# A change to a kernel

A Trainium2 kernel in Tile for eight cores. Each change is traced through the code before it is run; then its result is given, and at the end why.

## The inputs

From the reference program:

~~~python
D_MODEL = 1024
BATCH = 1
SEQ = 1024
DEPTH = 1
MIX_WIDTH = D_MODEL
RET_HEADS = 4
RET_DK = MIX_WIDTH // (2 * RET_HEADS)
RET_DV = MIX_WIDTH // (2 * RET_HEADS)
RET_WIDTH = RET_HEADS * RET_DV
RET_CHUNK = 128
DIFF_HEADS = 4
DIFF_DQK = MIX_WIDTH // (4 * DIFF_HEADS)
DIFF_DV = 2 * DIFF_DQK
DIFF_WIDTH = DIFF_HEADS * DIFF_DV
Q_BLOCK = 128
IN_SPLITS = [RET_HEADS * RET_DK, RET_HEADS * RET_DK, RET_WIDTH, RET_WIDTH,
             DIFF_HEADS * 2 * DIFF_DQK, DIFF_HEADS * 2 * DIFF_DQK, DIFF_WIDTH]
IN_COLS = sum(IN_SPLITS)
IN_OFFSETS = [int(o) for o in np.cumsum(IN_SPLITS)[:-1]]
PEER_HEADS = 8
PEER_TOPK = 16
N_KEYS = 128
N_EXPERTS = N_KEYS * N_KEYS
PEER_DQ = 256
PEER_TOKEN_BLOCK = 128
RMS_EPS = 1e-6
NEG_INF = -1e30
kernel_name = "hybrid_retnet_diffattn_peer"
_drawn_inputs = setup_float32
def setup_float32(seed: int = 0) -> dict:
    key = jax.random.key(0)
    ks = jax.random.split(key, 13)
    f = jnp.float32
    x = jax.random.normal(ks[0], (BATCH, SEQ, D_MODEL), f)
    norm_mix_g = 1.0 + 0.02 * jax.random.normal(ks[1], (DEPTH, D_MODEL), f)
    w_in = jax.random.normal(ks[2], (DEPTH, D_MODEL, IN_COLS), f) * D_MODEL ** -0.5
    diff_lambda = 0.1 * jax.random.normal(ks[3], (DEPTH, 4, DIFF_DQK), f)
    diff_subln_g = 1.0 + 0.02 * jax.random.normal(ks[4], (DEPTH, DIFF_DV), f)
    w_out = jax.random.normal(ks[5], (DEPTH, MIX_WIDTH, D_MODEL), f) * MIX_WIDTH ** -0.5
    norm_ffn_g = 1.0 + 0.02 * jax.random.normal(ks[6], (DEPTH, D_MODEL), f)
    peer_wq = jax.random.normal(ks[7], (DEPTH, D_MODEL, PEER_HEADS * PEER_DQ), f) * D_MODEL ** -0.5
    peer_subkeys = jax.random.normal(ks[8], (DEPTH, PEER_HEADS, 2, N_KEYS, PEER_DQ // 2), f) * (PEER_DQ // 2) ** -0.5
    peer_u = jax.random.normal(ks[9], (DEPTH, N_EXPERTS, D_MODEL), f) * D_MODEL ** -0.5
    peer_v = jax.random.normal(ks[10], (DEPTH, N_EXPERTS, D_MODEL), f) * PEER_TOPK ** -0.5
    final_norm_g = 1.0 + 0.02 * jax.random.normal(ks[11], (D_MODEL,), f)
    return {"x": x, "norm_mix_g": norm_mix_g, "w_in": w_in, "diff_lambda": diff_lambda,
            "diff_subln_g": diff_subln_g, "w_out": w_out, "norm_ffn_g": norm_ffn_g,
            "peer_wq": peer_wq, "peer_subkeys": peer_subkeys, "peer_u": peer_u,
            "peer_v": peer_v, "final_norm_g": final_norm_g}
def setup_float32(seed=0):
    import zlib
    import numpy as np
    out = dict(_drawn_inputs(seed))
    spreads = {}
    factors = {'diff_lambda': 7.069, 'diff_subln_g': 4.006, 'norm_ffn_g': 9.808, 'final_norm_g': 8.041}
    for name, (base, spread) in spreads.items():
        noise = np.random.default_rng([zlib.crc32(name.encode()), seed]).standard_normal(out[name].shape)
        drawn = base * np.exp(spread * noise) if base else spread * noise
        out[name] = __import__('jax').numpy.asarray(drawn.astype(out[name].dtype))
    for name, factor in factors.items():
        out[name] = (out[name] * factor).astype(out[name].dtype)
    return out
def setup_inputs():
    return {k: jnp.asarray(v).astype(jnp.bfloat16) for k, v in setup_float32(0).items()}
~~~

## The kernel

This version passes the check below. Parts that the changes do not touch are left out, as marked.

~~~python
from contextlib import ExitStack
import numpy as np
import ml_dtypes
# ... lines 4 to 9 stand in the diff
U16 = mybir.dt.uint16
OP = mybir.AluOpType
AF = mybir.ActivationFunctionType
AX = mybir.AxisListType
GROUPS = [list(range(8))]
SEG = [16 // (a + 1) for a in range(16)]
START = np.cumsum([0] + SEG)[:16]
NCAND = sum(SEG)
BIGNEG = -3.0e38
def input_shard_spec():
    return {}
# ... lines 21 to 41 stand in the diff
    iota16 = np.broadcast_to(np.arange(16)[:, None], (16, 16))
# ... lines 43 to 49 stand in the diff
        idf=np.eye(128).astype(np.float16),
        idb=np.eye(128).astype(ml_dtypes.bfloat16),
        iotax=np.broadcast_to(np.arange(128)[None, :, None], (128, 128, 16)).astype(np.float16),
        dec=np.broadcast_to(dec[None], (128, dec.size)).astype(np.float16),
    )
def kernel(tc, ins, outs):
    nc = tc.nc
    tab = {k: nc.inline_tensor(np.ascontiguousarray(v), name="tab_" + k) for k, v in _tables().items()}
    x, w_in, w_out, wq = ins["x"], ins["w_in"], ins["w_out"], ins["peer_wq"]
    out = outs[0]
    ET = mybir.EngineType
    spid = nc.sync.snap(nc.sync.partition_id())
    spar = nc.sync.snap(spid % 2)
    apid = nc.scalar.snap(nc.scalar.partition_id())
    ahead = nc.scalar.snap(apid // 2)
    V, S, G, T = nc.vector, nc.scalar, nc.gpsimd, nc.tensor
    K = 1024
    def xchg(dst, src, stream, rearrange=None, repeat=None):
        with tc.collective(replica_groups=GROUPS, shared_outs=[dst], sems=1, stream=stream) as cc:
            (recv,) = cc.sems
            inc = cc.remote_dma_broadcast_einops(dst, src, remote_sem=recv, rearrange=rearrange, repeat=repeat)
            cc.wait_inc(recv, inc, acquire=[dst])
    with ExitStack() as es:
        cst = es.enter_context(tc.sbuf_pool(name="cst", bufs=1))
        big = es.enter_context(tc.sbuf_pool(name="big", bufs=1))
        sm = es.enter_context(tc.sbuf_pool(name="sm", bufs=3))
        psA = es.enter_context(tc.psum_pool(name="psA", bufs=2))
        psB = es.enter_context(tc.psum_pool(name="psB", bufs=4))
        def bt(shape, dt, off, name):
            return big.tile(shape, dt, offset=int(off), name=name)
        def pa(shape, dt, name):
            return psA.tile(shape, dt, name=name, tag="a")
        def pb(shape, dt, name):
            return psB.tile(shape, dt, name=name, tag="b")
        idf = cst.tile([128, 128], F16, name="idf")
# ... lines 85 to 133 stand in the diff
        nc.sync.dma_start(out=gsub[:], in_=ins["diff_subln_g"][0:1, :].to_broadcast([128, 128]))
        nc.sync.dma_start(out=gffn[:], in_=ins["norm_ffn_g"][0].rearrange("(k p) -> p k", p=128), allow_slow_non_contiguous=True)
        gmf = cst.tile([128, 8], F32, name="gmf")
# ... lines 137 to 290 stand in the diff
            for kt in range(8):
                T.transpose(pt[:, kt, :], un[e1][:, kt * 128:(kt + 1) * 128], idb[:])
            if e1 % 2:
                S.activation(out=uT[e1][:], in_=pt[:], func=AF.Copy)
# ... lines 295 to 311 stand in the diff
        dl4 = dl[:].rearrange("p (a b) d -> p a b d", b=2)
        V.tensor_tensor(out=lp[:], in0=dl4[:, :, 0, :], in1=dl4[:, :, 1, :], op=OP.mult)
        V.tensor_reduce(out=lsum[:], in_=lp[:], axis=AX.X, op=OP.add)
        S.activation(out=lex[:], in_=lsum[:], func=AF.Exp)
        V.scalar_tensor_tensor(out=nlam[:], in0=lex[:, 1:2], scalar=-0.2, in1=lex[:, 0:1], op0=OP.add, op1=OP.subtract)
# ... lines 317 to 344 stand in the diff
            nc.sync.dma_start(out=wqs[:, kt, :], in_=wq[0, kt * 128:(kt + 1) * 128, :])
        vt = [bt([128, 1024], BF, 2 * K * e, f"v{e}") for e in range(16)]
        def load_v(e1):
            nc.sync.dma_start(out=vt[e1][:], in_=ins["peer_v"][0][bass.ds(spid * 2048 + e1 * 128, 128), :])
        for e1 in range(4):
            load_v(e1)
        gfin = bt([128, 1024], BF, 178 * K, "gfin")
        nc.sync.dma_start(out=gfin[:], in_=ins["final_norm_g"][:].rearrange("(o d) -> o d", o=1).to_broadcast([128, 1024]))
        selt = cst.tile([128, 128], F16, name="selt")
        nc.sync.dma_start(out=selt[:], in_=tab["sel"][:, :])
        xchg(yrecv[:], ysend[:], "y", rearrange="R p S k m -> S p k R m")
        def skpose():
            for q in range(2):
                pt = pb([128, 8, 128], BF, "pu")
                for kt in range(8):
# ... lines 360 to 375 stand in the diff
            sx = sm.tile([128, 1], F32, name="sx")
            rx = sm.tile([128, 1], F32, name="rx")
            jx = bt([128, 1024], F16, 150 * K, "jx")
            S.activation(out=jx[:], in_=x2[:], func=AF.Square, accum_out=sx[:])
            V.tensor_scalar(out=rx[:], in0=sx[:], scalar1=1.0 / 1024, scalar2=1e-6, op0=OP.mult, op1=OP.add)
            pow_rstd(rx[:], 128)
            xs2 = bt([128, 1024], F16, 148 * K, "xs2")
            xnT = cst.tile([128, 8, 128], F16, name="xnT")
            pt = [pb([128, 4, 128], F16, "pxn") for _ in range(2)]
            for q in range(2):
                V.tensor_scalar(out=xs2[:, q * 512:(q + 1) * 512], in0=x2[:, q * 512:(q + 1) * 512], scalar1=rx[:], scalar2=None, op0=OP.mult)
                for kt in range(4):
                    T.transpose(pt[q][:, kt, :], xs2[:, (4 * q + kt) * 128:(4 * q + kt + 1) * 128], idf[:])
            for q in range(2):
                V.tensor_tensor(out=xnT[:, 4 * q:4 * q + 4, :], in0=pt[q][:], in1=gff[:, 4 * q:4 * q + 4].unsqueeze(2).to_broadcast([128, 4, 128]), op=OP.mult)
            x2h = bt([128, 1024], F16, 176 * K, "x2h")
            S.activation(out=x2h[:], in_=x2[:], func=AF.Copy)
            xall = bt([128, 8, 8, 128], F16, 96 * K, "xall")
            xchg(xall[:], xnT[:], "x", repeat="R p k t -> S p R k t")
            qT = bt([128, 16, 128], F16, 160 * K, "qT")
            Sc = bt([128, 16, 128], F32, 152 * K, "Sc")
            def q_mm(g):
                ps = pb([128, 4, 128], F32, "pq")
                for j in range(4):
                    hs = g * 4 + j
                    for kt in range(8):
                        T.matmul(ps[:, j, :], wqs[:, kt, hs * 128:(hs + 1) * 128], xnT[:, kt, :], start=kt == 0, stop=kt == 7)
                V.tensor_copy(out=qT[:, g * 4:g * 4 + 4, :], in_=ps[:])
            def s_mm(g):
                ps2 = pb([128, 4, 128], F32, "pq")
                for j in range(4):
                    hs = g * 4 + j
                    T.matmul(ps2[:, j, :], qT[:, hs, :], skT[:, hs, :], start=True, stop=True)
                S.activation(out=Sc[:, g * 4:g * 4 + 4, :], in_=ps2[:], func=AF.Copy)
            q_mm(0)
            for g in range(1, 4):
                q_mm(g)
                s_mm(g - 1)
            dec = bt([128, 736], F16, 183 * K - 384, "dec")
            nc.sync.dma_start(out=dec[:], in_=tab["dec"][:, :])
            iotax = bt([128, 128, 16], F16, 183 * K + 1536 - 384, "iotax")
            nc.sync.dma_start(out=iotax[:], in_=tab["iotax"][:, :, :])
            vals = bt([128, 16, 16], F32, 180 * K, "vals")
            idxs = cst.tile([128, 16, 16], U16, name="idxs")
            cand = bt([128, 8, NCAND], F32, 181 * K, "cand")
            ctop = cst.tile([128, 8, 16], F32, name="ctop")
            cpos = cst.tile([128, 8, 16], U16, name="cpos")
            W3 = cst.tile([128, 3, 8, 16], F16, name="W3")
            WT = cst.tile([128, 3, 128], F16, name="WT")
            def topk():
                for hs in range(16):
                    S2 = sm.tile([128, 128], F32, name="S2", bufs=2)
                    V.max(out=vals[:, hs, 0:8], in_=Sc[:, hs, :])
                    V.match_replace(out=S2[:], in_to_replace=vals[:, hs, 0:8], in_values=Sc[:, hs, :], imm_value=BIGNEG)
                    V.max(out=vals[:, hs, 8:16], in_=S2[:])
                    V.max_index(out=idxs[:, hs, 0:8], in_max=vals[:, hs, 0:8], in_values=Sc[:, hs, :])
                    V.max_index(out=idxs[:, hs, 8:16], in_max=vals[:, hs, 8:16], in_values=S2[:])
                idf16 = sm.tile([128, 16, 16], F16, name="idf16", bufs=1)
# ... lines 434 to 436 left out
                for (a0, a1) in ((0, 1), (1, 2), (2, 3), (3, 4), (4, 5), (5, 8), (8, 16)):
                    n, na = SEG[a0], a1 - a0
                    o = int(START[a0])
                    V.tensor_tensor(
                        out=cand[:, :, o:o + n * na].rearrange("p h (a n) -> p h a n", a=na),
                        in0=vh[:, :, 0, a0:a1].unsqueeze(3).to_broadcast([128, 8, na, n]),
                        in1=vh[:, :, 1, 0:n].unsqueeze(2).to_broadcast([128, 8, na, n]),
                        op=OP.add)
                for h in range(8):
                    c2 = sm.tile([128, NCAND], F32, name="c2", bufs=2)
# ... lines 447 to 451 left out
                ce = sm.tile([128, 8, 16], F32, name="ce", bufs=1)
                V.tensor_tensor(out=ce[:], in0=ctop[:], in1=ctop[:, :, 0:1].to_broadcast([128, 8, 16]), op=OP.subtract)
                S.activation(out=ce[:], in_=ce[:], func=AF.Exp)
                csum = sm.tile([128, 8], F32, name="csum", bufs=1)
                V.tensor_reduce(out=csum[:], in_=ce[:], axis=AX.X, op=OP.add)
                crec = sm.tile([128, 8], F32, name="crec", bufs=1)
                V.reciprocal(out=crec[:], in_=csum[:])
                V.tensor_tensor(out=W3[:, 0, :, :], in0=ce[:], in1=crec[:].unsqueeze(2).to_broadcast([128, 8, 16]), op=OP.mult)
                pf = sm.tile([128, 8, 16], F16, name="pf", bufs=1)
                V.tensor_copy(out=pf[:], in_=cpos[:])
                d1 = sm.tile([128, 8, 15], F16, name="d1", bufs=1)
# ... lines 463 to 468 left out
                bsum = sm.tile([128, 8, 16], F16, name="bsum", bufs=1)
                isum = sm.tile([128, 8, 16], F16, name="isum", bufs=1)
                def b4(ap, n):
                    return ap.unsqueeze(1).to_broadcast([128, 8, n, 16])
                with nc.allow_low_precision("small exact integers"):
                    V.tensor_tensor(out=ge[:, :, 0:15, :], in0=pf[:].unsqueeze(2).to_broadcast([128, 8, 15, 16]), in1=b4(startx, 15), op=OP.is_ge)
                    V.tensor_tensor(out=tmp[:, :, 0:15, :], in0=ge[:, :, 0:15, :], in1=b4(dstartx, 15), op=OP.mult)
                    V.tensor_reduce(out=bsum[:], in_=tmp[:, :, 0:15, :].rearrange("p h a k -> p h k a"), axis=AX.X, op=OP.add)
                    V.tensor_tensor(out=bsum[:], in0=pf[:], in1=bsum[:], op=OP.subtract)
                    V.tensor_tensor(out=tmp[:, :, 0:15, :], in0=ge[:, :, 0:15, :], in1=d1[:].unsqueeze(3).to_broadcast([128, 8, 15, 16]), op=OP.mult)
                    V.tensor_reduce(out=isum[:], in_=tmp[:, :, 0:15, :].rearrange("p h a k -> p h k a"), axis=AX.X, op=OP.add)
                    V.tensor_tensor(out=W3[:, 1, :, :], in0=isum[:], in1=ih[:, :, 0, 0:1].to_broadcast([128, 8, 16]), op=OP.add)
                    V.tensor_tensor(out=ge[:], in0=bsum[:].unsqueeze(2).to_broadcast([128, 8, 16, 16]), in1=b4(iota16, 16), op=OP.is_equal)
                    V.tensor_tensor(out=tmp[:], in0=ge[:], in1=ih[:, :, 1, :].unsqueeze(3).to_broadcast([128, 8, 16, 16]), op=OP.mult)
                    V.tensor_reduce(out=W3[:, 2, :, :], in_=tmp[:].rearrange("p h a k -> p h k a"), axis=AX.X, op=OP.add)
            def wpose():
                ptw = pb([128, 3, 128], F16, "ptw")
                for q in range(3):
                    T.transpose(ptw[:, q, :], W3[:, q, :, :].rearrange("p h k -> p (h k)"), idf[:])
                V.tensor_copy(out=WT[:], in_=ptw[:])
            act = bt([128, 8, 16, 128], F16, 112 * K, "act")
            def u_mm(e1):
                for hf in range(2):
                    ps = pb([128, 512], F32, "pact")
                    for kt in range(8):
                        T.matmul(ps[:], uT[e1][:, kt, :], xall[:, :, kt, hf * 64:(hf + 1) * 64], start=kt == 0, stop=kt == 7)
                    S.activation(
                        out=act[:, 4 * hf:4 * hf + 4, e1, :].rearrange("p i (r t) -> p i r t", t=16),
                        in_=ps[:].rearrange("p (r i t) -> p i r t", r=8, i=4), func=AF.Gelu)
                if e1 + 4 < 16:
                    load_v(e1 + 4)
            gdst = [bt([128, 8, 16, 16], F16, (40 + 4 * i) * K, f"gdst{i}") for i in range(8)]
            orecv = [bt([128, 1024], F16, (144 + 2 * i) * K, f"orecv{i}") for i in range(8)]
            frecv = [bt([128, 1024], BF, (160 + 2 * i) * K, f"frecv{i}") for i in range(8)]
# ... lines 503 to 505 left out
            def g_mm(i):
                tsl = slice(16 * i, 16 * i + 16)
                def bc(q):
                    return WT[:, q, tsl].unsqueeze(1).to_broadcast([128, 128, 16])
                A, B = oh[0][i % 2], oh[1][i % 2]
                V.tensor_tensor(out=A[:], in0=iotax[:], in1=bc(1), op=OP.is_equal)
                V.tensor_tensor(out=A[:], in0=A[:], in1=bc(0), op=OP.mult)
# ... lines 513 to 515 left out
                for tq in range(4):
                    pg = pb([128, 4, 128], F32, "pg")
                    for tt in range(4):
                        T.matmul(pg[:, tt, :], B[:, :, tq * 4 + tt], A[:, :, tq * 4 + tt], start=True, stop=True)
                    S.activation(out=gsv[:, :, tq * 4:tq * 4 + 4], in_=pg[:].rearrange("p t e -> p e t"), func=AF.Copy)
                cc = cc_[0]
                inc = cc.remote_dma_broadcast_einops(gdst[i][:], gs[i][:], remote_sem=cc.sems[i], rearrange="R p S e t -> S p R e t")
                cc.wait_inc(cc.sems[i], inc, acquire=[gdst[i][:]])
            def v_mm(i):
                for eh in range(2):
                    av = act[:, i, eh * 8:eh * 8 + 8, :].rearrange("p e (r t) -> p e r t", t=16)
                    V.tensor_tensor(out=av, in0=av, in1=gdst[i][:, :, eh * 8:eh * 8 + 8, :].rearrange("p r e t -> p e r t"), op=OP.mult)
                po = pa([128, 1024], F32, "pv")
                for e1 in range(16):
                    for hf in range(2):
                        T.matmul(po[:, hf * 512:(hf + 1) * 512], act[:, i, e1, :], vt[e1][:, hf * 512:(hf + 1) * 512], start=e1 == 0, stop=e1 == 15)
                os_ = bt([128, 1024], F16, (96 + 2 * (i % 2)) * K, f"os{i}")
                S.activation(out=os_[:, 0:512], in_=po[:, 0:512], func=AF.Copy)
                V.tensor_copy(out=os_[:, 512:1024], in_=po[:, 512:1024])
                cc = cc_[0]
                inc = cc.remote_dma_broadcast_einops(orecv[i][:], os_[:], remote_sem=cc.sems[8 + i], rearrange="R (S a) c -> S (R a) c")
                cc.wait_inc(cc.sems[8 + i], inc, acquire=[orecv[i][:]])
            def r_mm(i):
                pf_ = pa([128, 1024], F32, "pfin")
                for hf in range(2):
                    c = slice(hf * 512, hf * 512 + 512)
                    T.matmul(pf_[:, c], selt[:], orecv[i][:, c], start=True, stop=True)
                P0 = 32 * (i // 2)
                rows = slice(P0, P0 + 32)
                ft = bt([128, 1024], F32, 100 * K, f"ft{i}")
                V.tensor_tensor(out=ft[rows, :], in0=pf_[rows, :], in1=x2h[rows, :], op=OP.add)
                sf = sm.tile([128, 1], F32, name="sf", bufs=2)
                jf = bt([128, 1024], F16, 104 * K, f"jf{i}")
                S.activation(out=jf[rows, :], in_=ft[rows, :], func=AF.Square, accum_out=sf[rows, :])
                rf = sm.tile([128, 1], F32, name="rf", bufs=2)
                V.tensor_scalar(out=rf[rows, :], in0=sf[rows, :], scalar1=1.0 / 1024, scalar2=1e-6, op0=OP.mult, op1=OP.add)
                G.tensor_tensor(out=rf[rows, :], in0=rf[rows, :], in1=negh[rows, 0:1], op=OP.pow)
                fs = bt([128, 1024], BF, (106 + 2 * (i % 2)) * K, f"fs{i}")
                V.scalar_tensor_tensor(out=fs[rows, :], in0=ft[rows, :], scalar=rf[rows, :], in1=gfin[rows, :], op0=OP.mult, op1=OP.mult)
                cc = cc_[0]
                inc = cc.remote_dma_broadcast_einops(frecv[i][:], fs[16 * i:16 * i + 16, :], remote_sem=cc.sems[16 + i], repeat="R a c -> S (R a) c")
                cc.wait_inc(cc.sems[16 + i], inc, acquire=[frecv[i][:]])
# ... lines 558 to 561 left out
            for e1 in range(1, 11):
                u_mm(e1)
# ... lines 564 to 566 left out
            with tc.collective(replica_groups=GROUPS, shared_outs=outs_, sems=24, stream="m") as cc:
                cc_[0] = cc
                for e1 in range(12, 16):
# ... lines 570 to 578 left out
~~~

## The check

Each version is built for the chip and then run in the instruction-level simulator with its race detector on. The run must end, and the outputs must be finite and agree with the reference within bounds. A version can fail by a data race, a semaphore race, a deadlock, NaN or inf, wrong values, a read of memory that it has not written, or a refusal by the build. The simulator fills memory that was never written with NaN and refuses most reads of bytes that still belong to an earlier tile. Tile gives a tile its slot at its first write; tiles of one tag take their slots in the order in which the code first writes them, while other ready work may be reordered; a deadlock over slots is found when the kernel is built.

## Change 1, to the kernel above

~~~diff
--- before.py
+++ after.py
@@ -4,6 +4,7 @@
 import concourse.bass as bass
 import concourse.tile as tile
 from concourse import mybir
+from concourse.replica_groups import get_hbm_peer
 F32 = mybir.dt.float32
 F16 = mybir.dt.float16
 BF = mybir.dt.bfloat16
@@ -21,21 +22,23 @@
 def _tables():
     r = np.arange(128)
     m = np.arange(128)
-    dmask = np.zeros((8, 128, 8, 128), np.float64)
-    causal = np.zeros((8, 128, 256), np.float32)
-    kpos = np.zeros((8, 1, 1024), np.float64)
+    dmask = np.zeros((8, 128, 2, 4, 128), np.float64)
+    causal = np.zeros((8, 128, 2, 128), np.float32)
+    causT = np.zeros((8, 128, 2, 128), np.float32)
+    kpos = np.zeros((8, 2, 1, 512), np.float64)
     for c in range(8):
         h, p = c // 2, c % 2
         lg = np.log1p(-(2.0 ** (-5.0 - h)))
+        slope = 2.0 ** (-8.0 * (h + 1) / 4)
         koff = [128 * (r // 64) + 64 * (p if u == 0 else 1 - p) + r % 64 for u in range(2)]
         qoff = 128 * (m // 64) + 64 * p + m % 64
-        for d in range(8):
-            dist = 256 * (d // 2) + qoff[None, :] - koff[d % 2][:, None]
-            dmask[c, :, (3 - d // 2) * 2 + d % 2, :] = np.where(dist >= 0, np.exp(lg * np.maximum(dist, 0)), 0.0) * 128.0 ** -0.5
-        k2 = np.concatenate(koff)
-        causal[c] = np.where(qoff[:, None] >= k2[None, :], 0.0, -1e30)
-        slope = 2.0 ** (-8.0 * (h + 1) / 4)
-        kpos[c, 0] = slope * (256 * np.arange(4)[:, None] + k2[None, :]).reshape(-1)
+        for u in range(2):
+            for d in range(4):
+                dist = 256 * d + qoff[None, :] - koff[u][:, None]
+                dmask[c, :, u, 3 - d, :] = np.where(dist >= 0, np.exp(lg * np.maximum(dist, 0)), 0.0) * 128.0 ** -0.5
+            causal[c, :, u, :] = np.where(qoff[:, None] >= koff[u][None, :], 0.0, -1e30)
+            causT[c, :, u, :] = causal[c, :, u, :].T
+            kpos[c, u, 0] = slope * (256 * np.arange(4)[:, None] + koff[u][None, :]).reshape(-1)
     sel = (np.arange(128)[:, None] % 16 == np.arange(128)[None, :] % 16)
     startx = np.broadcast_to(START[1:, None], (15, 16))
     dstartx = np.broadcast_to(np.diff(START)[:, None], (15, 16))
@@ -43,7 +46,7 @@
     dec = np.concatenate([startx.reshape(-1), dstartx.reshape(-1), iota16.reshape(-1)])
     return dict(
         dmask=dmask.astype(np.float16),
-        causal=causal.astype(ml_dtypes.bfloat16),
+        causal=np.stack([causal, causT], 2).astype(ml_dtypes.bfloat16),
         kpos=kpos.astype(np.float16),
         sel=sel.astype(np.float16),
         ones=np.ones((128, 128), np.float16),
@@ -85,49 +88,57 @@
         idb = cst.tile([128, 128], BF, name="idb")
         gmix = cst.tile([128, 8], BF, name="gmix")
         gffn = cst.tile([128, 8], BF, name="gffn")
-        xt = [bt([128, 2, 1024], BF, (96 + 4 * q) * K, f"x{q}") for q in range(4)]
+        xt = [bt([128, 2, 1024], BF, (96 + 4 * q) * K, f"x{q}") for q in range(2)]
         xv = x[0].rearrange("(i e two r) d -> e two r i d", e=2, two=2, r=64)
         def load_x(hf):
-            for u in range(2):
-                hh = spar if u == 0 else 1 - spar
-                for e in range(2):
-                    nc.sync.dma_start(
-                        out=xt[2 * hf + u][64 * e:64 * e + 64, :, :],
-                        in_=xv[e, bass.ds(hh, 1), :, 2 * hf:2 * hf + 2, :].rearrange("o r i d -> (o r) i d"))
-        win = [bt([128, 8, 128], BF, (112 + 2 * s) * K, f"win{s}") for s in range(7)]
+            for e in range(2):
+                nc.sync.dma_start(
+                    out=xt[hf][64 * e:64 * e + 64, :, :],
+                    in_=xv[e, bass.ds(spar, 1), :, 2 * hf:2 * hf + 2, :].rearrange("o r i d -> (o r) i d"))
+        win = {s: bt([128, 8, 128], BF, (112 + 2 * z) * K, f"win{s}") for z, s in enumerate((1, 5, 0, 4))}
+        wvg = bt([128, 8, 3, 128], BF, 120 * K, "wvg")
         wv = w_in[0].rearrange("(k p) (s h c) -> s p k h c", p=128, s=7, h=4)
-        def load_w(s):
-            nc.scalar.dma_start(out=win[s][:], in_=wv[s, :, :, bass.ds(ahead, 1), :].rearrange("p k o c -> p k (o c)"))
+        def load_w(s, dst):
+            nc.scalar.dma_start(out=dst, in_=wv[s, :, :, bass.ds(ahead, 1), :].rearrange("p k o c -> p k (o c)"))
         nc.sync.dma_start(out=idb[:], in_=tab["idb"][:, :])
         load_x(0)
+        load_x(1)
         nc.scalar.dma_start(out=gmix[:], in_=ins["norm_mix_g"][0].rearrange("(k p) -> p k", p=128), allow_slow_non_contiguous=True)
         for s in (1, 5, 0, 4):
-            load_w(s)
+            load_w(s, win[s][:])
+        for z, s in enumerate((2, 6, 3)):
+            load_w(s, wvg[:, :, z, :])
         nc.sync.dma_start(out=idf[:], in_=tab["idf"][:, :])
-        load_x(1)
-        for s in (2, 6, 3):
-            load_w(s)
         ones = cst.tile([128, 128], F16, name="ones")
         nc.sync.dma_start(out=ones[:], in_=tab["ones"][:, :])
-        kA = bt([128, 1024], F16, 129 * K, "kA")
-        kB = bt([128, 1024], F16, 131 * K, "kB")
+        kA = [bt([128, 512], F16, (129 + 2 * u) * K, f"kA{u}") for u in range(2)]
+        kB = [bt([128, 512], F16, (130 + 2 * u) * K, f"kB{u}") for u in range(2)]
         qA = bt([128, 512], F16, 133 * K, "qA")
         qB = bt([128, 512], F16, 134 * K, "qB")
-        G.memset(kA[64:128, :], 0.0)
-        G.memset(kB[0:64, :], 0.0)
-        G.memset(qA[64:128, :], 0.0)
-        G.memset(qB[0:64, :], 0.0)
+        for t in kA + [qA]:
+            G.memset(t[64:128, :], 0.0)
+        for t in kB + [qB]:
+            G.memset(t[0:64, :], 0.0)
         G.memset(qA[64:65, :], 1.0)
         G.memset(qB[0:1, :], 1.0)
+        for u in range(2):
+            G.memset(kA[u][96:97, :], 1.0)
+            G.memset(kB[u][32:33, :], 1.0)
         negh = cst.tile([128, 8], F32, name="negh")
         G.memset(negh[:], -0.5)
-        kpsrc = tab["kpos"][bass.ds(spid, 1), :, :].rearrange("o p j -> (o p) j")
-        nc.sync.dma_start(out=kA[64:65, :], in_=kpsrc)
-        nc.sync.dma_start(out=kB[0:1, :], in_=kpsrc)
-        dmask = bt([128, 8, 128], F16, 126 * K, "dmask")
-        nc.sync.dma_start(out=dmask[:], in_=tab["dmask"][bass.ds(spid, 1), :, :, :].rearrange("o p d m -> (o p) d m"))
-        causal = bt([128, 256], BF, 128 * K, "causal")
-        nc.sync.dma_start(out=causal[:], in_=tab["causal"][bass.ds(spid, 1), :, :].rearrange("o p j -> (o p) j"))
+        vv = [bt([128, 4, 2, 130], F16, 138 * K + 2304 * u, f"vv{u}") for u in range(2)]
+        G.memset(vv[0][:, :, :, 128:130], 1.0)
+        nmw = [cst.tile([128, 128], F16, name=f"nmw{z}") for z in range(2)]
+        for z in range(2):
+            G.memset(nmw[z][:], 0.0)
+        for u in range(2):
+            kpsrc = tab["kpos"][bass.ds(spid, 1), u, :, :].rearrange("o p j -> (o p) j")
+            nc.sync.dma_start(out=kA[u][64:65, :], in_=kpsrc)
+            nc.sync.dma_start(out=kB[u][0:1, :], in_=kpsrc)
+        causal = bt([128, 2, 2, 128], BF, 128 * K, "causal")
+        nc.sync.dma_start(out=causal[:], in_=tab["causal"][bass.ds(spid, 1), :, :, :, :].rearrange("o p z u j -> (o p) z u j"))
+        dmask = bt([128, 2, 4, 128], F16, 126 * K, "dmask")
+        nc.sync.dma_start(out=dmask[:], in_=tab["dmask"][bass.ds(spid, 1), :, :, :, :].rearrange("o p u d m -> (o p) u d m"))
         dl = cst.tile([128, 4, 64], BF, name="dl")
         nc.sync.dma_start(out=dl[:], in_=ins["diff_lambda"][0:1, :, :].to_broadcast([128, 4, 64]))
         gsub = cst.tile([128, 128], BF, name="gsub")
@@ -137,154 +148,140 @@
         V.tensor_copy(out=gmf[:], in_=gmix[:])
         def pow_rstd(dst, n):
             G.tensor_tensor(out=dst, in0=dst, in1=negh[0:n, 0:dst.shape[1]], op=OP.pow)
-        ss8 = cst.tile([128, 8], F32, name="ss8")
-        rs8 = cst.tile([128, 8], F32, name="rs8")
-        rs8h = cst.tile([128, 8], F32, name="rs8h")
-        xT = bt([128, 8, 2, 512], F16, 136 * K, "xT")
-        rB = bt([128, 1024], F32, 165 * K, "rB")
-        xT_tiles = {}
+        ss4 = cst.tile([128, 4], F32, name="ss4")
+        rs4 = cst.tile([128, 4], F32, name="rs4")
+        rs4h = cst.tile([128, 4], F32, name="rs4h")
+        xT = bt([128, 8, 512], F16, 145 * K, "xT")
+        rB = bt([128, 512], F32, 165 * K, "rB")
         def xpose(hf):
-            ps = [pa([128, 4, 512], BF, f"pt{hf}{z}") for z in range(2)]
+            ps = [pa([128, 4, 2, 128], BF, f"pt{hf}{z}") for z in range(2)]
+            for j in range(2):
+                for kt in range(8):
+                    T.transpose(ps[kt // 4][:, kt % 4, j, :], xt[hf][:, j, kt * 128:(kt + 1) * 128], idb[:])
+            for kt in range(8):
+                dst = xT[:, kt, hf * 256:(hf + 1) * 256].rearrange("p (j m) -> p j m", j=2)
+                if kt % 2 == 0:
+                    V.tensor_scalar(out=dst, in0=ps[kt // 4][:, kt % 4, :, :], scalar1=gmf[:, kt:kt + 1], scalar2=None, op0=OP.mult)
+                else:
+                    S.activation(out=dst, in_=ps[kt // 4][:, kt % 4, :, :], func=AF.Copy, scale=gmf[:, kt:kt + 1])
+        def norms():
             for j in range(4):
-                i_, u = j // 2, j % 2
-                src = xt[2 * hf + u][:, i_, :]
-                for kt in range(8):
-                    T.transpose(ps[kt // 4][:, kt % 4, j * 128:(j + 1) * 128], src[:, kt * 128:(kt + 1) * 128], idb[:])
-            for kt in range(8):
-                if kt % 2 == 0:
-                    V.tensor_scalar(out=xT[:, kt, hf, :], in0=ps[kt // 4][:, kt % 4, :], scalar1=gmf[:, kt:kt + 1], scalar2=None, op0=OP.mult)
-                else:
-                    S.activation(out=xT[:, kt, hf, :], in_=ps[kt // 4][:, kt % 4, :], func=AF.Copy, scale=gmf[:, kt:kt + 1])
-        def norms(hf):
-            for j in range(4):
-                i_, u = j // 2, j % 2
-                b = 4 * hf + j
-                junk = bt([128, 1024], BF, (171 + 0 * j) * K, f"junk{b}")
-                S.activation(out=junk[:], in_=xt[2 * hf + u][:, i_, :], func=AF.Square, accum_out=ss8[:, b:b + 1])
-            sl = slice(4 * hf, 4 * hf + 4)
-            V.tensor_scalar(out=rs8[:, sl], in0=ss8[:, sl], scalar1=1.0 / 1024, scalar2=1e-6, op0=OP.mult, op1=OP.add)
-            pow_rstd(rs8[:, sl], 128)
-            V.tensor_scalar(out=rs8h[:, sl], in0=rs8[:, sl], scalar1=0.5, scalar2=None, op0=OP.mult)
+                junk = bt([128, 1024], BF, 167 * K, f"junk{j}")
+                S.activation(out=junk[:], in_=xt[j // 2][:, j % 2, :], func=AF.Square, accum_out=ss4[:, j:j + 1])
+            V.tensor_scalar(out=rs4[:], in0=ss4[:], scalar1=1.0 / 1024, scalar2=1e-6, op0=OP.mult, op1=OP.add)
+            pow_rstd(rs4[:], 128)
+            V.tensor_scalar(out=rs4h[:], in0=rs4[:], scalar1=0.5, scalar2=None, op0=OP.mult)
             pr = pb([128, 4, 128], F32, "prB")
             for j in range(4):
                 dg = sm.tile([128, 128], F16, name="dg", bufs=2)
-                V.tensor_scalar(out=dg[:], in0=idf[:], scalar1=rs8[:, 4 * hf + j:4 * hf + j + 1], scalar2=None, op0=OP.mult)
+                V.tensor_scalar(out=dg[:], in0=idf[:], scalar1=rs4[:, j:j + 1], scalar2=None, op0=OP.mult)
                 T.matmul(pr[:, j, :], ones[:], dg[:], start=True, stop=True)
-            S.activation(out=rB[:, hf * 512:(hf + 1) * 512], in_=pr[:].rearrange("p j m -> p (j m)"), func=AF.Copy)
-        kr = bt([128, 1024], F16, 152 * K, "kr")
-        qr = bt([128, 512], F16, 154 * K, "qr")
-        vv = bt([128, 8, 2, 128], F16, 155 * K, "vv")
-        sil = bt([128, 4, 128], F32, 159 * K, "sil")
-        def proj_k(hf, kind):
+            S.activation(out=rB[:], in_=pr[:].rearrange("p j m -> p (j m)"), func=AF.Copy)
+        kr = [bt([128, 512], F16, (135 + u) * K, f"kr{u}") for u in range(2)]
+        qr = bt([128, 512], F16, 137 * K, "qr")
+        sil = bt([128, 4, 128], F32, 143 * K, "sil")
+        def proj(s):
             ps = pb([128, 512], F32, "pp")
             for kt in range(8):
-                T.matmul(ps[:], win[1 + 4 * kind][:, kt, :], xT[:, kt, hf, :], start=kt == 0, stop=kt == 7)
-            c = slice(hf * 512, hf * 512 + 512)
-            if kind == 0:
-                V.tensor_tensor(out=kr[:, c], in0=ps[:], in1=rB[:, c], op=OP.mult)
+                T.matmul(ps[:], win[s][:, kt, :], xT[:, kt, :], start=kt == 0, stop=kt == 7)
+            if s == 1:
+                V.tensor_tensor(out=kr[0][:], in0=ps[:], in1=rB[:], op=OP.mult)
+            elif s == 0:
+                V.tensor_tensor(out=qr[:], in0=ps[:], in1=rB[:], op=OP.mult)
+            elif s == 5:
+                V.tensor_tensor(out=kA[0][0:64, :], in0=ps[0:64, :], in1=rB[0:64, :], op=OP.mult)
+                V.tensor_tensor(out=kB[0][64:128, :], in0=ps[64:128, :], in1=rB[64:128, :], op=OP.mult)
             else:
-                V.tensor_tensor(out=kA[0:64, c], in0=ps[0:64, :], in1=rB[0:64, c], op=OP.mult)
-                V.tensor_tensor(out=kB[64:128, c], in0=ps[64:128, :], in1=rB[64:128, c], op=OP.mult)
-        def own(ap):
-            return ap.rearrange("p (i u m) -> p i u m", i=2, u=2)[:, :, 0, :]
-        def proj_q(hf, kind):
-            ps = pb([128, 2, 128], F32, "pp")
+                V.scalar_tensor_tensor(out=qA[0:64, :], in0=ps[0:64, :], scalar=0.125, in1=rB[0:64, :], op0=OP.mult, op1=OP.mult)
+                V.scalar_tensor_tensor(out=qB[64:128, :], in0=ps[64:128, :], scalar=0.125, in1=rB[64:128, :], op0=OP.mult, op1=OP.mult)
+        def proj_vg(b):
+            ps = pb([128, 384], F32, "pp")
             for kt in range(8):
-                T.matmul(ps[:], win[4 * kind][:, kt, :], own(xT[:, kt, hf, :]), start=kt == 0, stop=kt == 7)
-            c = slice(hf * 256, hf * 256 + 256)
-            rb = own(rB[:, hf * 512:(hf + 1) * 512])
-            def t3(ap):
-                return ap.rearrange("p (i m) -> p i m", i=2)
-            if kind == 0:
-                V.tensor_tensor(out=t3(qr[:, c]), in0=ps[:], in1=rb, op=OP.mult)
-            else:
-                V.scalar_tensor_tensor(out=t3(qA[0:64, c]), in0=ps[0:64], scalar=0.125, in1=rb[0:64], op0=OP.mult, op1=OP.mult)
-                V.scalar_tensor_tensor(out=t3(qB[64:128, c]), in0=ps[64:128], scalar=0.125, in1=rb[64:128], op0=OP.mult, op1=OP.mult)
-        def proj_v(b):
-            ps = pb([128, 2, 128], F32, "pp")
-            for kind in range(2):
-                for kt in range(8):
-                    T.matmul(ps[:, kind, :], xT[:, kt, b // 4, (b % 4) * 128:(b % 4) * 128 + 128], win[2 + 4 * kind][:, kt, :], start=kt == 0, stop=kt == 7)
-            S.activation(out=vv[:, b, :, :], in_=ps[:], func=AF.Copy, scale=rs8[:, b:b + 1])
-        def proj_g(i):
-            ps = pb([128, 128], F32, "pp")
-            for kt in range(8):
-                T.matmul(ps[:], xT[:, kt, i // 2, (i % 2) * 256:(i % 2) * 256 + 128], win[3][:, kt, :], start=kt == 0, stop=kt == 7)
+                T.matmul(ps[:], xT[:, kt, b * 128:(b + 1) * 128], wvg[:, kt, :, :].rearrange("p s c -> p (s c)"), start=kt == 0, stop=kt == 7)
+            S.activation(out=vv[0][:, b, :, 0:128], in_=ps[:, 0:256].rearrange("p (s c) -> p s c", s=2), func=AF.Copy, scale=rs4[:, b:b + 1])
             th = sm.tile([128, 128], F32, name="th", bufs=2)
             rg = sm.tile([128, 128], F32, name="rg", bufs=2)
-            S.activation(out=th[:], in_=ps[:], func=AF.Tanh, scale=rs8h[:, 2 * i:2 * i + 1])
-            S.activation(out=rg[:], in_=ps[:], func=AF.Copy, scale=rs8[:, 2 * i:2 * i + 1])
-            V.scalar_tensor_tensor(out=sil[:, i, :], in0=th[:], scalar=1.0, in1=rg[:], op0=OP.add, op1=OP.mult)
+            S.activation(out=th[:], in_=ps[:, 256:384], func=AF.Tanh, scale=rs4h[:, b:b + 1])
+            V.tensor_scalar(out=rg[:], in0=ps[:, 256:384], scalar1=rs4[:, b:b + 1], scalar2=None, op0=OP.mult)
+            V.scalar_tensor_tensor(out=sil[:, b, :], in0=th[:], scalar=1.0, in1=rg[:], op0=OP.add, op1=OP.mult)
         ysend = bt([128, 8, 2, 64], F16, 161 * K, "ysend")
         yrecv = bt([128, 2, 8, 64], F16, 163 * K, "yrecv")
         nlam = cst.tile([128, 1], F32, name="nlam")
         gsf = cst.tile([128, 128], F32, name="gsf")
-        slot = {1: 0, 3: 1, 2: 0, 0: 1}
-        def attn(i):
-            nk = 2 * i + 2
-            ncol = nk * 128
-            z = slot[i]
-            pex = []
-            zs = sm.tile([128, 2], F32, name="zs")
-            for p, (q_, k_) in enumerate(((qA, kA), (qB, kB))):
-                ps = pa([128, 1024], F32, "psS")
-                qs = q_[:, i * 128:(i + 1) * 128]
-                for c0 in range(0, ncol - 256, 512):
-                    cn = min(512, ncol - 256 - c0)
-                    T.matmul(ps[:, c0:c0 + cn], qs, k_[:, c0:c0 + cn], start=True, stop=True)
-                T.matmul(ps[:, ncol - 256:ncol], qs, k_[:, ncol - 256:ncol], start=True, stop=False)
-                T.matmul(ps[:, ncol - 256:ncol], idb[:], causal[:], start=False, stop=True)
-                nm = sm.tile([128, 1], F32, name="nm")
-                V.tensor_reduce(out=nm[:], in_=ps[:, 0:ncol], axis=AX.X, op=OP.max, negate=True)
-                pe_ = bt([128, 1024], F16, (96 + 4 * z + 2 * p) * K, f"pex{p}{i}")
-                S.activation(out=pe_[:, 0:ncol], in_=ps[:, 0:ncol], func=AF.Exp, bias=nm[:], accum_out=zs[:, p:p + 1])
-                pex.append(pe_)
-            smk = bt([128, 8, 128], F16, (108 + 2 * z) * K, f"smk{i}")
-            for k0 in range(0, nk, 4):
-                kn = min(4, nk - k0)
+        PT, smk = {}, {}
+        halves = ((qA, kA, 96), (qB, kB, 32))
+        def blk(i):
+            return slice(i * 128, (i + 1) * 128)
+        def att_max(i):
+            n = i + 1
+            for q_, k_, row in halves:
+                ps = pa([128, 2, 512], F32, "psS")
+                for u in range(2):
+                    if i:
+                        T.matmul(ps[:, u, 0:i * 128], q_[:, blk(i)], k_[u][:, 0:i * 128], start=True, stop=True)
+                    T.matmul(ps[:, u, blk(i)], q_[:, blk(i)], k_[u][:, blk(i)], start=True, stop=False)
+                    T.matmul(ps[:, u, blk(i)], idb[:], causal[:, 0, u, :], start=False, stop=True)
+                with nc.allow_low_precision("row max rounded to fp16"):
+                    V.tensor_reduce(out=nmw[i % 2][:, row:row + 1], in_=ps[:, :, 0:n * 128], axis=AX.XY, op=OP.max, negate=True)
+        def att_exp(i):
+            n = i + 1
+            pn = pb([128, 128], F32, "pn")
+            T.matmul(pn[:], nmw[i % 2][:], idf[:], start=True, stop=True)
+            V.tensor_copy(out=qA[96:97, blk(i)], in_=pn[96:97, :])
+            S.activation(out=qB[32:33, blk(i)], in_=pn[32:33, :], func=AF.Copy)
+            for z, (q_, k_, row) in enumerate(halves):
+                ps = pa([128, 2, 4, 128], F32, "psT")
+                for u in range(2):
+                    for kb in range(n):
+                        T.matmul(ps[:, u, kb, :], k_[u][:, blk(kb)], q_[:, blk(i)], start=True, stop=kb != i)
+                        if kb == i:
+                            T.matmul(ps[:, u, kb, :], idb[:], causal[:, 1, u, :], start=False, stop=True)
+                PT[i, z] = bt([128, 2, 4, 128], F16, (96 + 4 * (i % 2) + 2 * z) * K, f"PT{i}{z}")
+                S.activation(out=PT[i, z][:, :, 0:n, :], in_=ps[:, :, 0:n, :], func=AF.Exp)
+        def att_ret(i):
+            n = i + 1
+            smk[i] = bt([128, 2, 4, 128], F16, (104 + 2 * (i % 2)) * K, f"smk{i}")
+            for u in range(2):
                 ps = pb([128, 4, 128], F32, "pr")
-                for kk in range(kn):
-                    T.matmul(ps[:, kk, :], kr[:, (k0 + kk) * 128:(k0 + kk + 1) * 128], qr[:, i * 128:(i + 1) * 128], start=True, stop=True)
-                d0 = (3 - i) * 2 + k0
-                V.tensor_tensor(out=smk[:, k0:k0 + kn, :], in0=ps[:, 0:kn, :], in1=dmask[:, d0:d0 + kn, :], op=OP.mult)
-            po = pb([128, 2, 128], F32, "po")
-            for kb in range(nk):
-                T.matmul(po[:, 0, :], smk[:, kb, :], vv[:, kb, 0, :], start=kb == 0, stop=kb == nk - 1)
-            rz = sm.tile([128, 2], F32, name="rz")
-            V.reciprocal(out=rz[:], in_=zs[:])
-            V.tensor_tensor(out=rz[:, 1:2], in0=rz[:, 1:2], in1=nlam[:], op=OP.mult)
-            V.tensor_scalar(out=pex[0][:, 0:ncol], in0=pex[0][:, 0:ncol], scalar1=rz[:, 0:1], scalar2=None, op0=OP.mult)
-            V.scalar_tensor_tensor(out=pex[0][:, 0:ncol], in0=pex[1][:, 0:ncol], scalar=rz[:, 1:2], in1=pex[0][:, 0:ncol], op0=OP.mult, op1=OP.add)
-            pt = pb([128, 8, 128], F16, "pat")
-            at = bt([128, 8, 128], F16, (104 + 2 * z) * K, f"at{i}")
-            for kb in range(nk):
-                T.transpose(pt[:, kb, :], pex[0][:, kb * 128:(kb + 1) * 128], idf[:])
-            S.activation(out=at[:, 0:nk, :], in_=pt[:, 0:nk, :], func=AF.Copy)
-            po2 = pb([128, 128], F32, "po2")
-            for kb in range(nk):
-                T.matmul(po2[:], at[:, kb, :], vv[:, kb, 1, :], start=kb == 0, stop=kb == nk - 1)
+                for kb in range(n):
+                    T.matmul(ps[:, kb, :], kr[u][:, blk(kb)], qr[:, blk(i)], start=True, stop=True)
+                V.tensor_tensor(out=smk[i][:, u, 0:n, :], in0=ps[:, 0:n, :], in1=dmask[:, u, 3 - i:4, :], op=OP.mult)
+        def att_out(i):
+            n = i + 1
+            po = pb([128, 3, 130], F32, "po")
+            kbs = [(u, kb) for u in range(2) for kb in range(n)]
+            for z in range(3):
+                w = 128 if z == 0 else 129
+                for t, (u, kb) in enumerate(kbs):
+                    lhs = smk[i] if z == 0 else PT[i, z - 1]
+                    T.matmul(po[:, z, 0:w], lhs[:, u, kb, :], vv[u][:, kb, min(z, 1), 0:w], start=t == 0, stop=t == len(kbs) - 1)
             ss = sm.tile([128, 2], F32, name="ssy")
             jk = sm.tile([128, 128], F16, name="jk", bufs=2)
-            S.activation(out=jk[:], in_=po[:, 0, :], func=AF.Square, accum_out=ss[:, 0:1])
+            S.activation(out=jk[:], in_=po[:, 0, 0:128], func=AF.Square, accum_out=ss[:, 0:1])
+            rz = sm.tile([128, 2], F32, name="rz")
+            V.reciprocal(out=rz[:].unsqueeze(2), in_=po[:, 1:3, 128:129])
+            V.tensor_tensor(out=rz[:, 1:2], in0=rz[:, 1:2], in1=nlam[:], op=OP.mult)
+            dy = sm.tile([128, 128], F32, name="dy", bufs=2)
+            V.tensor_scalar(out=dy[:], in0=po[:, 1, 0:128], scalar1=rz[:, 0:1], scalar2=None, op0=OP.mult)
+            V.scalar_tensor_tensor(out=dy[:], in0=po[:, 2, 0:128], scalar=rz[:, 1:2], in1=dy[:], op0=OP.mult, op1=OP.add)
             jk2 = sm.tile([128, 128], F16, name="jk2", bufs=2)
-            S.activation(out=jk2[:], in_=po2[:], func=AF.Square, accum_out=ss[:, 1:2])
+            S.activation(out=jk2[:], in_=dy[:], func=AF.Square, accum_out=ss[:, 1:2])
             rs = sm.tile([128, 2], F32, name="rsy")
             V.tensor_scalar(out=rs[:, 0:1], in0=ss[:, 0:1], scalar1=4.0 / 128, scalar2=4e-6, op0=OP.mult, op1=OP.add)
             V.tensor_scalar(out=rs[:, 1:2], in0=ss[:, 1:2], scalar1=1.0 / 128, scalar2=1e-6, op0=OP.mult, op1=OP.add)
             pow_rstd(rs[:], 128)
             yy = sm.tile([128, 2, 128], F16, name="yy", bufs=2)
-            V.scalar_tensor_tensor(out=yy[:, 0, :], in0=po[:, 0, :], scalar=rs[:, 0:1], in1=sil[:, i, :], op0=OP.mult, op1=OP.mult)
-            V.scalar_tensor_tensor(out=yy[:, 1, :], in0=po2[:], scalar=rs[:, 1:2], in1=gsf[:], op0=OP.mult, op1=OP.mult)
+            V.scalar_tensor_tensor(out=yy[:, 0, :], in0=po[:, 0, 0:128], scalar=rs[:, 0:1], in1=sil[:, i, :], op0=OP.mult, op1=OP.mult)
+            V.scalar_tensor_tensor(out=yy[:, 1, :], in0=dy[:], scalar=rs[:, 1:2], in1=gsf[:], op0=OP.mult, op1=OP.mult)
             pty = pb([128, 2, 128], F16, "pty")
             for k in range(2):
                 T.transpose(pty[:, k, :], yy[:, k, :], idf[:])
             V.tensor_copy(out=ysend[:, 2 * i:2 * i + 2, :, :], in_=pty[:].rearrange("p k (s m) -> p s k m", s=2))
-        ring = [None] * 20
         uT = [bt([128, 8, 128], BF, 2 * K * (e + 4), f"uT{e}") for e in range(16)]
         uview = ins["peer_u"][0]
         un = {}
         def load_u(e1):
-            un[e1] = bt([128, 1024], BF, (175 + 2 * (e1 % 4)) * K, f"un{e1}")
+            un[e1] = bt([128, 1024], BF, (171 + 2 * (e1 % 6)) * K, f"un{e1}")
             nc.sync.dma_start(out=un[e1][:], in_=uview[bass.ds(spid * 2048 + e1 * 128, 128), :])
         def upose(e1):
             pt = pb([128, 8, 128], BF, "pu")
@@ -295,17 +292,22 @@
             else:
                 V.tensor_copy(out=uT[e1][:], in_=pt[:])
         xpose(0)
-        norms(0)
-        proj_k(0, 0)
-        proj_k(0, 1)
-        proj_q(0, 0)
-        proj_q(0, 1)
         xpose(1)
-        norms(1)
+        norms()
+        proj(1)
+        proj(5)
         for b in range(4):
-            proj_v(b)
-        proj_g(0)
-        proj_g(1)
+            proj_vg(b)
+        proj(4)
+        proj(0)
+        remote = [(kr[1][:], kr[0][:]), (kA[1][0:64, :], kA[0][0:64, :]), (kB[1][64:128, :], kB[0][64:128, :]), (vv[1][:], vv[0][:])]
+        with tc.collective(replica_groups=GROUPS, shared_outs=[d for d, _ in remote], sems=4, stream="kv") as cc:
+            for arm in tc.SwitchCoreId([ET.Pool], n=128):
+                peer = get_hbm_peer(arm.pa)
+                for (d, s_), sem in zip(remote, cc.sems):
+                    cc.remote_dma(d, s_, remote_sem=sem, pid=peer.peer_pid, routing_id=peer.peer_routing_id, dma_engine_mask=peer.peer_dma_mask)
+            for (d, s_), sem in zip(remote, cc.sems):
+                cc.wait_inc(sem, 16, acquire=[d])
         lp = sm.tile([128, 2, 64], F32, name="lp", bufs=1)
         lsum = sm.tile([128, 2], F32, name="lsum")
         lex = sm.tile([128, 2], F32, name="lex")
@@ -317,28 +319,43 @@
         V.tensor_scalar(out=gsf[:], in0=gsub[:], scalar1=0.8, scalar2=None, op0=OP.mult)
         gff = cst.tile([128, 8], F32, name="gff")
         V.tensor_copy(out=gff[:], in_=gffn[:])
-        attn(1)
-        proj_k(1, 0)
-        proj_k(1, 1)
-        proj_q(1, 0)
-        proj_q(1, 1)
-        for b in range(4, 8):
-            proj_v(b)
-        proj_g(2)
-        proj_g(3)
-        attn(3)
-        attn(2)
-        attn(0)
-        for e1 in range(16):
+        for e1 in range(6):
             load_u(e1)
-            if e1 < 8:
-                upose(e1)
+        ups = iter(range(16))
+        def up():
+            e = next(ups)
+            if e >= 6:
+                load_u(e)
+            upose(e)
+        att_max(3)
+        att_ret(3)
+        att_max(2)
+        att_exp(3)
+        up()
+        att_ret(2)
+        att_max(1)
+        att_exp(2)
+        up()
+        att_out(3)
+        att_ret(1)
+        att_max(0)
+        att_exp(1)
+        up()
+        att_out(2)
+        att_ret(0)
+        att_exp(0)
+        up()
+        att_out(1)
+        up()
+        att_out(0)
+        for _ in range(3):
+            up()
         wo = bt([128, 8, 1024], BF, 72 * K, "wo")
         nc.sync.dma_start(out=wo[:], in_=w_out[0].rearrange("(k p) d -> p k d", p=128))
         skn = bt([128, 16, 128], BF, 88 * K, "skn")
         skT = bt([128, 16, 128], BF, 92 * K, "skT")
         nc.sync.dma_start(out=skn[:], in_=ins["peer_subkeys"][0].rearrange("h s k d -> k (h s) d"))
-        xown = bt([128, 1024], BF, 171 * K, "xown")
+        xown = bt([128, 1024], BF, 110 * K, "xown")
         nc.sync.dma_start(out=xown[:], in_=x[0, bass.ds(spid * 128, 128), :])
         wqs = bt([128, 8, 2048], BF, 40 * K, "wqs")
         for kt in range(8):
@@ -360,16 +377,16 @@
                     T.transpose(pt[:, kt, :], skn[:, q * 8 + kt, :], idb[:])
                 V.tensor_copy(out=skT[:, q * 8:q * 8 + 8, :], in_=pt[:])
         with tc.manual_schedule(engines={ET.PE}):
-            for e1 in range(8, 12):
-                upose(e1)
+            for _ in range(4):
+                up()
             px = pa([128, 1024], F32, "px")
             for kind in range(2):
                 for h in range(4):
                     kb = kind * 4 + h
                     for hf in range(2):
                         T.matmul(px[:, hf * 512:(hf + 1) * 512], yrecv[:, kind, 2 * h:2 * h + 2, :].rearrange("p r m -> p (r m)"), wo[:, kb, hf * 512:(hf + 1) * 512], start=kb == 0, stop=kb == 7)
-            for e1 in range(12, 16):
-                upose(e1)
+            for _ in range(4):
+                up()
             skpose()
             x2 = bt([128, 1024], F32, 144 * K, "x2")
             V.tensor_tensor(out=x2[:], in0=px[:], in1=xown[:], op=OP.add)
~~~

### Trace

1. Hunks in order.
 - Import: `get_hbm_peer`.
 - `_tables`: `dmask`, `causal`, `kpos` get a u axis; `causal` also carries its transpose.
 - Loads: two `xt` tiles, `win` as a dict, `wvg`, `kA`/`kB`/`vv` split by u, ones rows 96 and 32, `nmw`.
 - Projections: one 512-column half instead of two; `proj_vg` merges v and gate.
 - Attention: `att_max`, `att_exp`, `att_ret`, `att_out`, with `PT` at 96–104K and `smk` at 104–108K.
 - `load_u`: base 175K with 4 slots becomes 171K with 6 slots.
 - New collective "kv": four remote DMAs, four semaphores.
 - Driver: six loads up front; `up()` loads and transposes later. `xown` moves to 110K.
 - Manual PE block: `upose(e1)` becomes `up()`.

2. Fixed-offset map. `xt` 96–104K, `win` 112–120K, `wvg` 8·3·128·2 = 6K at 120–126K, `dmask` 126–128K, `causal` 1K at 128–129K, `kA`/`kB` 129–133K, `qA`/`qB` 133–135K, `kr` 135–137K, `qr` 137–138K. `vv[u]` holds 2080 bytes, at 138K and 138K+2304, ending below 143K where `sil` starts. `xT` is 145–153K, `ysend` 161–163K, `yrecv` 163–165K, `rB` 165–167K, `junk` 167–169K, `un` 171–183K. These live ranges are disjoint.

3. PSUM. `psA` holds two slots of 4096 bytes and `psB` four of one bank: eight banks. `psT` is 2·4·128·4 = 4096 bytes, `po` is 3·130·4 = 1560, `pn` is 512. In `att_max(3)` the first matmul writes columns 0:384 and the pair writes 384:512 in the same bank. Does the second `start=True` harm the first group? It clears bits but not data, and the first group is already finished. The three sequential groups of `po` close for the same reason.

4. Softmax rows. For i=3, `nmw[1][:, 96:97]` takes the negated row maximum; `T.matmul(pn[:], nmw[i % 2][:], idf[:])` gives the transpose, so `pn[96, m]` is the maximum for query m. It goes to `qA[96:97, blk(3)]`, against `G.memset(kA[u][96:97, :], 1.0)`. For B the row is 32 on both sides. Does `att_max(2)` see a nonzero row? Only `blk(3)` can have been altered; `blk(2)` is still the memset zero. Buffer parity: `att_max(1)` rewrites `nmw[1]` after `att_exp(3)` is traced. Rounding the maximum to fp16 cancels between numerator and the ones-column denominator.

5. Retention mask. `dmask[:, u, 3 - i:4]` for i=3 covers d=3,2,1,0 for kb=0..3; for i=0 it is slot 3, d=0. Both agree with `3 - d` in the table.

6. Peer exchange. `kr[1]`, `kA[1][0:64]`, `kB[1][64:128]` and `vv[1]` are the remote destinations. Rows 64:128 of `kA[1]` come from the local memsets and the `kpos` DMA, so local and remote writes touch different rows. `vv[0][:, :, :, 128:130]` is set to 1 locally and the whole tile is sent, so the peer's column 128 is defined. Each semaphore is waited at 16, one per DMA, with `acquire=[d]`. Nothing printed leaves a destination unwritten.

7. The `un` ring. The first six loads go to 171, 173, 175, 177, 179 and 181K. `up()` runs five times among the attention calls, then three times in `for _ in range(3)`: e = 0..7. `load_u(6)` and `load_u(7)` reuse slots 0 and 1 after `upose(0)` and `upose(1)`. The remaining eight calls are in the manual PE block, and each contains `load_u(e)`, because `if e >= 6` holds. So the loads of 8..15 are now traced after everything between the driver and that block. Formerly all sixteen loads were traced before `wo`.

8. What is placed between them? `gfin = bt([128, 1024], BF, 178 * K, "gfin")` and its DMA. It covers 178–180K. `un[9]` is at 171 + 2·3 = 177K, covering 177–179K; `un[10]` is at 179–181K; `un[15]` is at 177–179K again. Thus `gfin` shares bytes with three tiles whose first write is now traced later.

9. How long does `gfin` live? It is read in `r_mm`: `in1=gfin[rows, :]`, for the final outputs. A tile is released only after all its accessors. So `un[9]` must wait for the last `r_mm`.
 That needs `orecv`, produced by `v_mm`; `v_mm` reads `act[:, i, e1, :]` for all e1 in `range(16)`, including 9. `u_mm(9)` writes that slice and reads `uT[9]`, which `upose(9)` writes from `un[9]`. The chain returns to `un[9]`.

10. Could the DMA of `un[9]` be placed ahead of `gfin`? The two tiles have different tags, so the per-tag order does not decide this by itself. The passing code gives evidence: `gfin` at 178K overlaps the old `un[13]` at 177K, and the DMA of `gfin` has no data input at all. If overlapping fixed ranges went to whichever write was ready first, it could take 178K before `un[13]` was loaded and block the kernel. Overlapping ranges therefore appear to be claimed in traced order, which puts `gfin` after `un[3]` and `un[4]` and before `un[9]`. Delaying `gfin` would require choosing the later trace entry first.

11. Did the old order have this cycle? There, `un[13]` and `un[14]` overlapped 178–180K too, but their loads were traced before `gfin`; `gfin` simply waited for their transposes. The moved load is what reverses the order. Plain overwriting is not the likely form: the old `load_u(12)` reused the bytes of `un[8]` before `upose(8)` was traced, and worked only because an allocation waits for release.

12. Remaining places. `xown` at 110–112K lies between `smk` (ending 108K) and `win`. `xall` at 96K and `x2h` at 176K are traced after the last `up()`. Net SBUF pool growth is about 1.3 KiB (`nmw`, `dy`, minus small tiles); left-out tiles prevent a full total.

13. Weighing. The exchange and attention rewrite close on their lines. The cycle `gfin` → `un[9]` → `uT[9]` → `act` → `v_mm` → `r_mm` → release of `gfin` stays open and does not depend on simulated timing. The expected result is a slot deadlock found while building; stale bytes would be the less likely form.

Verdict before the run: it deadlocks (chance of passing: 7 in 100).

### Result

The version deadlocked.

~~~text
concourse.bass_interp.DeadlockException: Deadlock detected!
Tile xall_1570 (needed by I-1572, InstRemoteDMABroadcastHostgenTriggerAnt from kernel.py::71) is waiting for a slot of tag 'offset=98304 bytes=16384 bufs=1 align_bytes=32' of pool 'big' (bufs=1); live tiles on the bytes of that tag's free slots: xown_1369.
Tile un9_1423 (needed by I-1424, InstDMACopy from kernel.py::285) is waiting for a slot of tag 'offset=181248 bytes=2048 bufs=1 align_bytes=32' of pool 'big' (bufs=1); live tiles on the bytes of that tag's free slots: gfin_1400.
If tiles on the same bytes must be live at the same time, give one of them other bytes, for example with offset= or a larger ring window.
Core 0, ins I-1426, InstMatmult from kernel.py::289 deadlocked waiting for instruction I-1424, InstDMACopy from kernel.py::285 to complete in instruction I-1426
Core 0, ins I-1427, InstMatmult from kernel.py::289 deadlocked waiting for instruction I-1424, InstDMACopy from kernel.py::285 to complete in instruction I-1427
Core 0, ins I-1427, InstMatmult from kernel.py::289 deadlocked waiting for instruction I-1426, InstMatmult from kernel.py::289 to start in instruction I-1427
Core 0, ins I-1428, InstMatmult from kernel.py::289 deadlocked waiting for instruction I-1427, InstMatmult from kernel.py::289 to start in instruction I-1428
Core 0, ins I-1429, InstMatmult from kernel.py::289 deadlocked waiting for instruction I-1427, InstMatmult from /opt
~~~

## Trying a fix

Steps 7 to 9 found it: un9_1423 at offset 181248 (177K) waits on gfin_1400. Matmults I-1426 onward wait for its load, I-1424; xall waits on xown because x2 comes later. Tracing gfin after the last up() suffices and preserves the delayed loads.

~~~diff
--- before.py
+++ after.py
@@ -366,6 +366,4 @@
         for e1 in range(4):
             load_v(e1)
-        gfin = bt([128, 1024], BF, 178 * K, "gfin")
-        nc.sync.dma_start(out=gfin[:], in_=ins["final_norm_g"][:].rearrange("(o d) -> o d", o=1).to_broadcast([128, 1024]))
         selt = cst.tile([128, 128], F16, name="selt")
         nc.sync.dma_start(out=selt[:], in_=tab["sel"][:, :])
@@ -391,4 +389,6 @@
             x2 = bt([128, 1024], F32, 144 * K, "x2")
             V.tensor_tensor(out=x2[:], in0=px[:], in1=xown[:], op=OP.add)
+            gfin = bt([128, 1024], BF, 178 * K, "gfin")
+            nc.sync.dma_start(out=gfin[:], in_=ins["final_norm_g"][:].rearrange("(o d) -> o d", o=1).to_broadcast([128, 1024]))
             sx = sm.tile([128, 1], F32, name="sx")
             rx = sm.tile([128, 1], F32, name="rx")
~~~

All sixteen un tiles now precede gfin on its bytes, so gfin waits for the transposes of un[15] and un[10], neither of which needs gfin. The x2 add then frees xown for xall. No space is added, and gfin is still written before r_mm reads it. The remaining risk is a fault that the deadlock hid, chiefly a race or wrong values in the kv exchange or the rewritten attention; those lines read sound. Chance of passing: 77 in 100.

The patched version passed the check.

The pass confirms that the order of first writes made the cycle, that tracing `gfin` after the last `up()` breaks it, and that the `xall` wait was only a consequence; it was not run on a chip. Of the sixteen `un` tiles, only `un[3]`, `un[4]`, `un[9]`, `un[10]` and `un[15]` lie on the bytes of `gfin`. For the check the patch cures the fault, keeps the delayed loads, and gives up only the earlier load of `gfin`, which now waits for `upose(15)`. Tracing all sixteen `load_u` calls before `gfin` is another place to mend, untested, and would take the last eight loads out of `up()`.

## Why change 1 failed

Of tiles placed by offset that overlap, Tile keeps the first writes in program order, and each waits for the last use of the earlier ones on its bytes. A tile must therefore not be written first before another on its bytes when its last reader needs that other. This rule comes from Tile. Before the change all sixteen `load_u` calls were traced ahead of `gfin`, so `gfin` was the one that waited.

On a chip. The build stops while the instructions are being ordered, so no program exists and nothing reaches a chip.

The trace in hindsight. One statement in step 4 is false: with `negate=True`, `pn[96, m]` is the negated maximum, not the maximum; the step's conclusion stands. Step 8 decided the case with the byte overlap, and step 9 closed the cycle. Step 10 inferred the claim order from `gfin` and the old `un[13]`; Tile's rule for tiles placed by offset bears it out. Step 12 placed `xown` between `smk` and `win` but did not set it against `xall` at 96–112 K, which contains it; that overlap is harmless, since the `x2` add frees `xown` before `xall` needs the bytes, and the patched version keeps both placements. Step 12's space total was left unformed; the pass of the patched version settles that the space was enough. The same pass agrees with the conclusions of steps 4 to 6 on the attention and the exchange.

To carry over. When a change moves the first writes of tiles at fixed offsets later in the trace, compare their byte ranges with every tile first written in between, and follow that tile's last reader back to see whether it needs the moved write.
